# A change to a kernel

A Trainium2 kernel in raw Bass. Each change is traced through the code before it is run; then its result is given, and at the end why.

## The inputs

From the reference program:

~~~python
D_MODEL = 1024
BATCH = 1
SEQ = 256
DEPTH = 2
N_MIXERS = 4
N_MEM = 256
EPS = 1e-6
NEG = -1e30
D_FF = ((8 * D_MODEL // 3 + 255) // 256) * 256
POOL_WINDOWS = (2, 4, 8, 16)
POOL_GROUP = D_MODEL // len(POOL_WINDOWS)
NSA_HEADS = 16
NSA_KV_HEADS = 4
NSA_HEAD_DIM = D_MODEL // NSA_HEADS
NSA_CMP_BLOCK = 32
NSA_CMP_STRIDE = 16
NSA_SEL_BLOCK = 64
NSA_N_SELECT = 16
NSA_WINDOW = 512
NSA_CMP_HIDDEN = 4 * NSA_HEAD_DIM
NSA_Q_BLOCK = 64
NSA_KV_WIDTH = NSA_KV_HEADS * NSA_HEAD_DIM
NSA_FORCE = 1e4
NSA_IN_WIDTH = D_MODEL + 6 * NSA_KV_WIDTH + 3 * NSA_HEADS
GLA_HEADS = 4
GLA_DK = D_MODEL // 2 // GLA_HEADS
GLA_DV = D_MODEL // GLA_HEADS
GLA_GATE_RANK = 16
GLA_TAU = 16.0
GLA_CHUNK = 64
GLA_IN_WIDTH = 2 * GLA_HEADS * GLA_DK + 2 * GLA_HEADS * GLA_DV + GLA_GATE_RANK
CONV_WIDTH = 31
XATTN_HEADS = 4
XATTN_HEAD_DIM = D_MODEL // XATTN_HEADS
F32 = jnp.float32
DEPTH_2 = 1
HEAD_DIM = 64
DIFF_HEADS = 4
DIFF_V_DIM = 2 * HEAD_DIM
DSA_HEADS = 4
DSA_LATENT = 128
def setup_inputs(seed=0):
    out = dict(first_inputs(seed))
    for name, value in second_inputs(seed + 1).items():
        if name != "x":
            out[name + "_2"] = value
    return out
def setup_inputs(seed=0):
    import zlib
    import numpy as np
    out = dict(_drawn_inputs(seed))
    spreads = {}
    factors = {'ffn1_norm': 3.989,
     'mix_norm': 3.039,
     'xattn_norm': 8.0,
     'mem_norm': 8.0,
     'ffn2_norm': 5.268,
     'pool_b': 2.711,
     'norm_mix_2': 4.531,
     'gate_b_2': 8.0,
     'diff_lambda_2': 6.101,
     'diff_subln_2': 8.0,
     'dsa_kv_norm_2': 8.0,
     'norm_mlp_2': 3.582}
    for name, (base, spread) in spreads.items():
        noise = np.random.default_rng([zlib.crc32(name.encode()), seed]).standard_normal(out[name].shape)
        drawn = base * np.exp(spread * noise) if base else spread * noise
        out[name] = __import__('jax').numpy.asarray(drawn.astype(out[name].dtype))
    for name, factor in factors.items():
        out[name] = (out[name] * factor).astype(out[name].dtype)
    return out
~~~

## The kernel

This version passes the check below. Parts that the changes do not touch are left out, as marked.

~~~python
import math
from contextlib import ExitStack
import numpy as np
import concourse.bass as bass
from concourse import mybir
F32 = mybir.dt.float32
F32R = mybir.dt.float32r
ALU = mybir.AluOpType
ACT = mybir.ActivationFunctionType
AX = mybir.AxisListType.X
P = 128
D = 1024
S = 256
T = S // P
KD = D // P
# ... lines 16 to 19 left out
BIG = 3.0e38
# ... lines 21 to 23 left out
N_CMP, CMP_BLOCK, CMP_STRIDE, CMP_HID = 15, 32, 16, 256
COLS = dict(aq=0, ak=512, av=1024, bq=1536, bkv=2048, biq=2176, bik=2432, biw=2464,
            cq=2472, ck=2728, cv=2984, g=3240)
N_BUCKETS, MAX_DISTANCE = 32, 128
# ... lines 28 to 30 left out
C_IDENT, C_FLIP, C_CAUSAL, C_CMP, C_VIS = 0, 128, 256, 512, 544
C_HOT, C_BAND, C_END = 546, 930, 930 + 4 * 384
def constant_table():
# ... lines 34 to 45 left out
    half = N_BUCKETS // 2
    nf = np.maximum(dist, 1).astype(np.float32)
    large = half + (np.log(nf / np.float32(half)) / np.float32(math.log(MAX_DISTANCE / half))
                    * np.float32(N_BUCKETS - half)).astype(np.int32)
    bucket = np.where(dist < half, dist, np.minimum(large, N_BUCKETS - 1))
    bucket = np.where(dist < 0, N_BUCKETS, bucket)
    c[bucket, C_HOT + np.arange(384)] = 1.0
    for w, win in enumerate(POOL_WINDOWS):
        for tile, to in ((0, np.arange(S)), (1, np.arange(P, S))):
# ... lines 55 to 73 left out
def build(nc, A, out):
    ds = bass.ds
    with ExitStack() as ctx:
# ... lines 77 to 85 left out
        aT_hi = sb("aT_hi", [P, KD, S], F32R)
        aT_lo = sb("aT_lo", [P, KD, S], F32R)
        hs = sb("hs", [P, T, 512])
        hT_hi = sb("hT_hi", [P, 4, S], F32R)
        hT_lo = sb("hT_lo", [P, 4, S], F32R)
        gain = sb("gain", [P, 2, D])
        cst = sb("cst", [P, C_HOT])
        area = sb("area", [P, 14000])
        zero = sb("zero", [P, 512], F32R)
        small = sb("small", [P, 68])
        ps = ctx.enter_context(nc.psum_tensor("ps", [P, 8, 512], F32))
        ident = cst[:, C_IDENT:C_IDENT + 128]
        ssq, rstd = small[:, 0:2], small[:, 4:6]
        minus_half = small[:, 6:8]
        col_ss, col_var = small[:, 64:66], small[:, 66:68]
        nmx, den, rec = small[:, 8:14], small[:, 14:20], small[:, 20:26]
# ... lines 102 to 122 left out
        scored, maxed, exped, weighed = sem("scored"), sem("maxed"), sem("exped"), sem("weighed")
        probs_turned, probs_kept, pv_done = sem("probs_turned"), sem("probs_kept"), sem("pv_done")
        o_hi, o_kept = sem("o_hi"), sem("o_kept")
        cmp_scored, cmp_centred, cmp_exped, cmp_weighed = (sem(f"cmp_{n}") for n in ("scored", "centred", "exped", "weighed"))
        cmp_turned, cmp_kept = sem("cmp_turned"), sem("cmp_kept")
        cmp_hid_turned, cmp_hid_kept = sem("cmp_hid_turned"), sem("cmp_hid_kept")
        pos_in, w2_in, gelu_made, cmp_made = (sem(n) for n in ("pos_in", "w2_in", "gelu_made", "cmp_made"))
# ... lines 130 to 142 left out
        qT = area[:, 4096:6144].rearrange("p (k s) -> p k s", k=KD)
# ... lines 144 to 147 left out
        xnf = xn[:, :, :].rearrange("p t n -> p (t n)")
        hsf = hs[:, :, :].rearrange("p t n -> p (t n)")
        Pb = [xnf[:, 512 * b:512 * b + 512] for b in range(4)]
        nmx4, den4, rec4 = small[:, 26:34], small[:, 34:42], small[:, 42:50]
        cross_P = [xnf[:, 256 * b:256 * b + 256] for b in range(4)]
        cross_bank = (2, 3, 6, 7)
        spare = gain[:, 1, :]
        ksT = area[:, 6144:7168].rearrange("p (g s) -> p g s", g=4)
        kwT = area[:, 7168:8192].rearrange("p (g s) -> p g s", g=4)
# ... lines 157 to 160 left out
        nsaP = [area[:, 9344 + 2048 * b:11392 + 2048 * b].rearrange("p (r n) -> p r n", r=4) for b in range(2)]
        nsaPc = [a.rearrange("p (r n) -> p r n", r=4) for a in (area[:, 13440:13952], hsf[:, 512:1024])]
        cmpP = hsf[:, 0:512].rearrange("p (t h n) -> p t h n", t=T, h=NSA_H)[:, :, :, 0:N_CMP]
        cmp_max, cmp_rec = (spare[:, c:c + 32].rearrange("p (t h) -> p t h", t=T) for c in (320, 352))
# ... lines 165 to 171 stand in the diff
        vcmp = spare[0:15, 64:320]
        aTf_hi = aT_hi[:, :, :].rearrange("p k s -> p (k s)")
        aTf_lo = aT_lo[:, :, :].rearrange("p k s -> p (k s)")
        yT = area[:, 0:2048].rearrange("p (k s) -> p k s", k=KD)
# ... lines 176 to 193 left out
        oA = hsf.rearrange("p (t h e) -> p t h e", t=T, h=4)
        PTd = hsf.rearrange("p (h m q) -> p h m q", h=4, m=2)
# ... lines 196 to 198 left out
        Ps = [xnf[:, 256 * b:256 * b + 256] for b in range(4)]
        moba_bias = gain[:, 0, :].rearrange("p (h k) -> p h k", h=4)
        dsa_bias = (xnf[:, 1056:1568].rearrange("p (h k) -> p h k", h=4), bias)
# ... lines 202 to 204 left out
        lat_ss, lat_rstd = small[:, 8:10], small[:, 10:12]
# ... lines 206 to 211 left out
        o_lat, score_part = xnf[:, 1056:1568], xnf[:, 1568:1824]
# ... lines 213 to 218 left out
        work = [xnf[:, 1056:1184], xnf[:, 1184:1440]]
        top8 = [xnf[:, 1824:1832], xnf[:, 1960:1968]]
        subln, kv_gain = xnf[:, 1568:1696], xnf[:, 1832:1960]
# ... lines 222 to 226 left out
        ada_bias = (area[:, 8192:9216], hsf)
        ones = area[:, 13872:14000]
        ssw, root_in, root_out = small[:, 2:4], small[:, 8:12], small[:, 12:16]
# ... lines 230 to 232 left out
        neg_lam, lam2 = small[:, 60:61], small[:, 58:60]
        ss8, var8, rstd8, minus_half8 = (small[:, c:c + 8] for c in (26, 34, 42, 50))
# ... lines 235 to 279 left out
        def _(sp):
# ... lines 281 to 444 left out
            sp.dma_start(cst[:, :], A["constants"][:, 0:C_HOT]).then_inc(const_in, 16)
# ... lines 446 to 453 left out
        def _(pool):
# ... lines 455 to 469 left out
            def load_skew(b):
                pool.dma_start(skew, bass.AP(dist_dram.tensor, 4 * 384 * b, [[1, P], [384, 4], [1, S]])).then_inc(skew_in, 16)
# ... lines 472 to 484 left out
            class Pool:
# ... lines 486 to 591 left out
                def sparse_inputs(self):
# ... lines 593 to 603 left out
                    pool.tensor_tensor(dsa_bias[0], bias[:, :, P:S], sel[0].to_broadcast([P, 4, P]), ALU.add).then_inc(masked, 1)
# ... lines 605 to 618 left out
            pool.memset(minus_half, -0.5).then_inc(pool_step, 1)
# ... lines 620 to 623 left out
        def _(act):
# ... lines 625 to 686 left out
            class Act:
# ... lines 688 to 749 left out
                def ffn(self, w_in, w_out, mem=False, last=False):
# ... lines 751 to 796 left out
                    act.activation(hT_hi[:, 2:4, P:S], hid[:, 1], ACT.Copy).then_inc(hT_hi_made, 1)
# ... lines 798 to 813 left out
                def head(self):
                    stages.next()
                    fresh[0] = False
                    for t in range(T):
                        if t == 0:
                            act.wait_ge(x_half, 2 * x_updates.n - 1)
                            act.activation(hsf, x[:, t, :], ACT.Square, accum_out=ssq[:, t:t + 1]).then_inc(squared, 1)
                        act.wait_ge(squared, c_sq.next())
                        if t:
                            act.wait_ge(x_half, 2 * x_updates.n)
                            act.activation(hsf, x[:, t, :], ACT.Square, accum_out=ssq[:, t:t + 1]).then_inc(squared, 1)
                            act.wait_ge(squared, c_sq.next())
                        act.wait_ge(x_weighed, t + 1)
                        act.activation(hsf, xn[:, t, :], ACT.Square, accum_out=ssw[:, t:t + 1], scale=1.0 / 32).then_inc(squared, 1)
# ... lines 828 to 835 left out
                def query(self, l):
                    enter()
                    def evac(c, b):
                        if c == 0:
                            return act.activation(hs[:, 0, :], ps[:, b, :], ACT.Copy)
                        return act.activation(qT[:, 4:6, :], ps[:, b, :], ACT.Copy, scale=1.0 / 16)
                    def keep_q(c):
                        if c == 0:
                            act.wait_ge(q_turned, l + 1)
                            act.activation(qT[:, 0:2, :], ps[:, half_of_banks(chunk_no.n - 1), :], ACT.Copy, scale=1.0 / 16)\
# ... lines 846 to 848 left out
                def cross_exps(self, u):
                    b = 2 * (u % 4)
                    act.wait_ge(maxed, units.n + u + 1)
                    if u >= 4:
                        act.wait_ge(probs_turned, units.n + u - 3)
                    act.activation(cross_P[u % 4], ps[:, cross_bank[u % 4], 0:S], ACT.Exp, bias=nmx4[:, b:b + 1],
                                   accum_out=den4[:, b:b + 1]).then_inc(exped, 1)
                def cross(self, l):
                    enter()
                    of_values = half_of_banks(chunk_no.n - 1)
                    def keep(u):
                        h, t = u // 2, u % 2
                        act.wait_ge(probs_turned, units.n + u + 1)
                        if h >= 2:
                            act.wait_ge(pv_done, groups.n + h - 1)
                        act.activation(PTc(h)[:, :, t * P:(t + 1) * P],
                                       ps[:, 4 - of_values + u % 2, 0:S].rearrange("p (m q) -> p m q", m=2),
# ... lines 866 to 904 left out
                def nsa_inputs(self):
                    enter()
                    def evac(c, b):
                        if c in (1, 2):
                            return act.activation(qT[:, 4 * c - 4:4 * c - 2, :], ps[:, b, :], ACT.Copy, scale=0.125)
                        if c in (3, 4):
                            return act.drain()
                        if c in (5, 6):
                            return act.activation((ksT, kwT)[c - 5][:, 0:2, :], ps[:, b, :], ACT.Copy)
# ... lines 914 to 924 left out
                def nsa_compress(self):
# ... lines 926 to 929 left out
                    for v in range(2):
                        if v == 0:
                            split(0)
                        done.next(2 * v)
                        act.wait_ge(consumed[2 * v + 1], done.next(2 * v + 1))
                        act.activation(hid_rows[v], ps[0:4 * N_CMP, 4 + v, 0:CMP_HID],
# ... lines 936 to 945 stand in the diff
                    def exps(u):
                        U, t, b = units.n + u, u // 4 % 2, 2 * (u % 4)
                        w = P * (t + 1)
                        act.wait_ge(maxed, U + 1)
                        for j, (c, n) in enumerate(((0, w), (w, w))):
                            last = act.activation(Pb[u % 4][:, c:c + n], Pb[u % 4][:, c:c + n], ACT.Exp, scale=-1.0,
                                                  bias=nmx4[:, b + j:b + j + 1], accum_out=den4[:, b + j:b + j + 1])
                        last.then_inc(exped, 1)
                    def keep(u):
                        gi, t, r = u // 4, u // 4 % 2, u % 4
                        act.wait_ge(probs_turned, units.n + u + 1)
# ... lines 957 to 965 left out
                    def keep_cmp(gi):
                        act.wait_ge(cmp_turned, gi + 1)
                        if gi >= 2:
# ... lines 969 to 980 stand in the diff
                            exps(u + 3)
                        if u % 4 == 2:
                            keep_cmp(u // 4)
# ... lines 984 to 989 left out
                def wide_inputs(self):
                    enter()
                    def evac(c, b):
# ... lines 993 to 1001 left out
                        at = slice(512 * max(c - 1, 0), 512 * max(c - 1, 0) + 512)
                        act.wait_ge(dve_evac, chunk_no.n + 1)
                        return act.activation(bgate[:, :, at], bgate[:, :, at], ACT.Sigmoid)
                    def rectify(c):
                        if c == 7:
                            act.wait_ge(lam_summed, 2)
                            act.activation(lam2, lam2, ACT.Exp).then_inc(lam_made, 1)
# ... lines 1009 to 1022 left out
                def exps(self, u, segs, U, depth=2):
                    b = 2 * (u % depth)
                    act.wait_ge(maxed, U + 1)
                    for j, (c, n) in enumerate(segs):
                        last = act.activation(Pb[u % depth][:, c:c + n], Pb[u % depth][:, c:c + n], ACT.Exp, scale=-1.0,
                                              bias=nmx[:, b + j:b + j + 1], accum_out=den[:, b + j:b + j + 1])
                    last.then_inc(exped, 1)
                def diff(self):
                    enter()
                    def exps(u):
                        w = P * (u % 2 + 1)
                        self.exps(u, ((0, w), (w, w)), units.n + u, depth=3)
                    def keep(u):
                        w = P * (u % 2 + 1)
                        act.wait_ge(probs_turned, units.n + u + 1)
# ... lines 1038 to 1043 left out
                    act.activation(small[:, 62:63], minus_half[:, 0:1], ACT.Exp)
                    exps(0)
                    exps(1)
                    for u in range(8):
                        keep(u)
                        if u + 2 < 8:
                            exps(u + 2)
# ... lines 1051 to 1077 left out
                def sparse_exps(self, u):
                    w = sparse_unit(u)[3]
                    act.wait_ge(maxed, units.n + u + 1)
                    act.activation(Ps[u % 4][:, 0:w], Ps[u % 4][:, 0:w], ACT.Exp, scale=-1.0, bias=nmx[:, u % 4:u % 4 + 1],
                                   accum_out=den[:, u % 4:u % 4 + 1]).then_inc(exped, 1)
                def sparse(self):
# ... lines 1084 to 1086 left out
                    def keep(u):
                        kind, h, t, w = sparse_unit(u)
                        act.wait_ge(probs_turned, units.n + u + 1)
# ... lines 1090 to 1132 left out
                def mlp(self):
# ... lines 1134 to 1164 left out
                    act.activation(hT_hi[:, :, P:S], hid[:, 1], ACT.Copy).then_inc(hT_hi_made, 1)
# ... lines 1166 to 1178 left out
        def _(dve):
# ... lines 1180 to 1199 left out
            def split_half(slot, part):
                if part == 0:
                    dve.wait_ge(hi_ready[slot], uses.next(slot))
                half = slice(1024 * part, 1024 * part + 1024)
# ... lines 1204 to 1261 left out
            class Dve:
# ... lines 1263 to 1313 left out
                def weigh_tile(self, m, t, src, to, modulate=False):
                    dve.wait_ge(rstd_made, 2 * m + t + 1)
                    for c, done_with in enumerate((cols_normed, rows_normed)):
                        half = slice(512 * c, 512 * c + 512)
# ... lines 1318 to 1344 left out
                def ffn(self, w_in, w_out, mem=False, last=False):
# ... lines 1346 to 1408 left out
                    dve.tensor_tensor(hT_lo[:, 2:4, P:S], hid[:, 1], hT_hi[:, 2:4, P:S], ALU.subtract).then_inc(hT_made, 1)
# ... lines 1410 to 1440 left out
                def head(self):
                    stages.next()
                    dve.wait_ge(mod_kept, 4)
                    for t in range(T):
                        dve.wait_ge(rstd_made, 20 + 2 * (t + 1))
                        for c, done_with in enumerate((cols_normed, rows_normed)):
                            half = slice(512 * c, 512 * c + 512)
                            step(dve.scalar_tensor_tensor(out=xn[:, t, half], in0=x[:, t, half], scalar=root_out[:, 2 * t + 1:2 * t + 2],
                                                          in1=gain[:, 1, half], op0=ALU.mult, op1=ALU.mult))
                            dve.tensor_tensor(xn[:, t, half], xn[:, t, half], mod[:, half], ALU.add).then_inc(done_with, 1)
# ... lines 1451 to 1459 left out
                def pool(self):
                    stages.next()
                    def add(t):
                        y = hsf.rearrange("p (c n) -> p c n", c=2)
                        step(dve.tensor_tensor(y, ps[:, 4 + 2 * t:6 + 2 * t, :], pool_s.rearrange("p (c n) -> p c n", c=2), ALU.mult))
                        dve.tensor_tensor(x[:, t, :], x[:, t, :], hsf, ALU.add).then_inc(x_half, 1)
# ... lines 1466 to 1473 left out
                def query(self, l):
                    enter()
                    def evac(c, b):
                        if c == 0:
                            return dve.tensor_copy(hs[:, 1, :], ps[:, b + 1, :])
                        return dve.tensor_scalar(qT[:, 6:8, :], ps[:, b + 1, :].rearrange("p (k n) -> p k n", k=2),
                                                 1.0 / 16, None, ALU.mult)
                    def keep_q(c):
                        if c == 0:
                            dve.wait_ge(q_turned, l + 1)
                            dve.tensor_scalar(qT[:, 2:4, :], ps[:, half_of_banks(chunk_no.n - 1) + 1, :].rearrange("p (k n) -> p k n", k=2),
# ... lines 1485 to 1488 left out
                def cross_top(self, u):
                    dve.wait_ge(scored, units.n + u + 1)
                    dve.tensor_reduce(nmx4[:, 2 * (u % 4):2 * (u % 4) + 1], ps[:, cross_bank[u % 4], 0:S], AX.X, ALU.max, negate=True)                       .then_inc(maxed, 1)
# ... lines 1492 to 1550 left out
                def nsa_inputs(self):
                    enter()
                    def evac(c, b):
                        if c in (1, 2):
                            return dve.tensor_scalar(qT[:, 4 * c - 2:4 * c, :],
                                                     ps[:, b + 1, :].rearrange("p (k n) -> p k n", k=2), 0.125, None, ALU.mult)
                        if c in (3, 4):
# ... lines 1558 to 1560 left out
                            for g in range(4):
                                for a in range(2):
                                    half = slice(64 * a, 64 * a + 64)
                                    src = ps[half, b + g // 2, 256 * (g % 2) + a:256 * (g % 2) + a + 255]
                                    win = bass.AP(src.tensor, src.offset, [list(src.ap[0]), [2, 16], [16, N_CMP]])
                                    last = dve.tensor_tensor(blk[half, v, :, g, :], win,
                                                             posT[half, 16 * v:16 * v + 16].unsqueeze(2)
                                                             .to_broadcast([64, 16, N_CMP]), ALU.add)
                            return last
                        if c in (5, 6):
                            return dve.tensor_copy((ksT, kwT)[c - 5][:, 2:4, :], ps[:, b + 1, :])
# ... lines 1572 to 1575 left out
                    def split_first(c):
                        if c == 5:
                            dve.wait_ge(blk_hi, 1)
                            dve.tensor_tensor(first_lo[:, 0:960], area[:, 9344:10304], first_hi[:, 0:960], ALU.subtract)\
# ... lines 1580 to 1585 stand in the diff
                    dve.wait_ge(aT_hi_made, c_turned.next())
                    dve.tensor_tensor(aTf_lo[:, 960:1920], area[:, 10304:11264], aTf_hi[:, 960:1920], ALU.subtract).then_inc(aT_made, 1)
                    for s in (2, 3, 0, 1):
                        split(s)
                    for v in range(2):
                        done.next(2 * v)
# ... lines 1592 to 1613 stand in the diff
                        dve.wait_ge(exped, units.n + u + 1)
                        step(dve.reciprocal(rec4[:, b:b + 2], den4[:, b:b + 2]))
                        for j in range(2):
                            p = Pb[u % 4][:, w * j:w * j + w]
# ... lines 1618 to 1620 left out
                    def out_lo(gi):
                        g, t = gi // 2, gi % 2
                        dve.wait_ge(o_hi, groups.n + gi + 1)
                        at = (slice(None), slice(2 * g, 2 * g + 2), slice(t * P, (t + 1) * P))
                        dve.tensor_tensor(aT_lo[at], ps[:, 7, 0:256].rearrange("p (j q) -> p j q", j=2),
                                          aT_hi[at], ALU.subtract).then_inc(o_kept, 1)
                    def centre_cmp():
                        mask = cst[:, C_CMP:C_CMP + 32].rearrange("p (t n) -> p t n", t=T)[:, :, 0:N_CMP]
                        dve.wait_ge(cmp_scored, 2)
                        for par in range(2):
                            scores = ps[:, 6 + par, 0:256].rearrange("p (t h n) -> p t h n", t=T, h=NSA_H // 2)[:, :, :, 0:N_CMP]
                            step(dve.tensor_tensor(cmpP[:, :, par::2, :], scores,
                                                   mask.unsqueeze(2).to_broadcast([P, T, NSA_H // 2, N_CMP]), ALU.add))
                        step(dve.tensor_reduce(cmp_max, cmpP, AX.X, ALU.max))
                        dve.tensor_tensor(cmpP, cmpP, cmp_max.unsqueeze(3).to_broadcast(every), ALU.subtract)\
                            .then_inc(cmp_centred, 1)
                    def weigh_cmp():
                        dve.wait_ge(cmp_exped, 1)
                        step(dve.tensor_reduce(cmp_rec, cmpP, AX.X, ALU.add))
                        step(dve.reciprocal(cmp_rec, cmp_rec))
# ... lines 1641 to 1654 stand in the diff
                            out_lo(u // 4 - 1)
                    out_lo(7)
                    units.next(32)
                    groups.next(8)
                    leave()
                def wide_inputs(self):
                    enter()
                    def evac(c, b):
                        if c == 1:
                            dve.tensor_copy(ikT, ps[:, b + 1, 0:S])
# ... lines 1665 to 1702 left out
                def index_sums(self, t):
# ... lines 1704 to 1718 left out
                    step(dve.tensor_tensor(wk, wk, cst[:, C_CAUSAL + S - w:C_CAUSAL + S], ALU.add))
                def index_top(self, t, rounds):
                    for _ in range(rounds):
                        step(dve.max(top8[t], work[t]))
                        step(dve.match_replace(work[t], top8[t], work[t], -BIG))
# ... lines 1724 to 1727 left out
                def diff(self):
                    enter()
                    def top(u):
                        U, h, t, b = units.n + u, u // 2, u % 2, 2 * (u % 3)
                        w = P * (t + 1)
                        dve.wait_ge(scored, U + 1)
                        if u >= 3:
                            dve.wait_ge(probs_turned, U - 2)
                        for j in range(2):
                            last = dve.tensor_tensor_reduce(Pb[u % 3][:, w * j:w * j + w], ps[:, 2 * (u % 3) + j, 0:w],
                                                            bias[:, h, S - w:S], -1.0, BIG, ALU.add, ALU.min,
                                                            nmx[:, b + j:b + j + 1])
                        last.then_inc(maxed, 1)
                    def weigh(u):
                        b, w = 2 * (u % 3), P * (u % 2 + 1)
                        p0, p1 = Pb[u % 3][:, 0:w], Pb[u % 3][:, w:2 * w]
# ... lines 1744 to 1749 left out
                    top(0)
                    top(1)
                    for u in range(8):
                        weigh(u)
                        if u + 2 < 8:
                            top(u + 2)
# ... lines 1756 to 1758 left out
                def sparse_inputs(self):
                    enter()
                    sq = xnf[:, 0:1024]
                    step(dve.tensor_tensor(sq, hsf, hsf, ALU.mult))
# ... lines 1763 to 1771 left out
                    def norm_results(c):
                        if c == 0:
                            dve.wait_ge(powered, 1)
                            o8 = hsf.rearrange("p (u e) -> p u e", u=8)
# ... lines 1776 to 1788 left out
                    def keep_keys(c):
                        if c == 1:
                            dve.wait_ge(branch_kept, 3)
                            dve.tensor_copy(kvT, ps[:, half_of_banks(chunk_no.n + 1), 0:S]).then_inc(kvT_made, 1)
# ... lines 1793 to 1796 left out
                def sparse_top(self, u):
                    kind, h, t, w = sparse_unit(u)
                    dve.wait_ge(scored, units.n + u + 1)
                    if u >= 4:
                        dve.wait_ge(probs_turned, units.n + u - 3)
# ... lines 1802 to 1806 left out
                    dve.tensor_tensor_reduce(Ps[u % 4][:, 0:w], ps[:, sparse_bank[u % 4], 0:w], b, -1.0, BIG, ALU.add, ALU.min,
                                             nmx[:, u % 4:u % 4 + 1]).then_inc(maxed, 1)
# ... lines 1809 to 1865 left out
                def mlp(self):
# ... lines 1867 to 1892 left out
                    dve.tensor_tensor(hT_lo[:, :, P:S], hid[:, 1], hT_hi[:, :, P:S], ALU.subtract).then_inc(hT_made, 1)
                    for s in range(4):
                        done.n[s] += (rounds + 1, rounds + 1, rounds - 1, rounds - 1)[s]
                    def add(t, c):
                        half = slice(512 * c, 512 * c + 512)
# ... lines 1898 to 1923 left out
        def _(pe):
# ... lines 1925 to 1936 left out
            def chunk(pair, n, outs, ready=None, between=None, rows_from=None, half=None):
# ... lines 1938 to 1942 left out
                for j, (kind, *a, o) in enumerate(outs):
                    for k in range(KD):
# ... lines 1945 to 1965 left out
                        if half and j == 0 and k == KD - 1:
                            last.then_inc(half, 1)
# ... lines 1968 to 2001 left out
            class Pe:
# ... lines 2003 to 2064 left out
                def ffn(self, w_in, w_out, mem=False, last=False):
# ... lines 2066 to 2102 left out
                    def turn(i):
                        turn_tile(i, 0, 6, S)
                        turn_tile(i, 1, 6, S).then_inc(hid_turned, 1)
# ... lines 2106 to 2166 left out
                def pool(self):
# ... lines 2168 to 2171 left out
                    for t in range(T):
                        tok = slice(t * P, (t + 1) * P)
# ... lines 2174 to 2181 left out
                def query(self, l):
# ... lines 2183 to 2185 left out
                    def turn_queries():
                        pe.wait_ge(act_evac, chunk_no.n - 1)
                        pe.wait_ge(dve_evac, chunk_no.n - 1)
                        for k in range(4):
                            for t in range(T):
                                c = S * (k % 2) + P * t
# ... lines 2192 to 2198 left out
                def cross_score(self, u):
# ... lines 2200 to 2202 left out
                    for j in range(2):
                        last = pe.matmul(ps[:, cross_bank[u % 4], 0:S], qT[:, 2 * h + j, t * P:(t + 1) * P], kT[:, 2 * h + j, :],
                                         start=j == 0, stop=j == 1)
                    last.then_inc(scored, 1)
                def cross(self, l):
                    stages.next()
                    of_values = half_of_banks(chunk_no.n - 1)
                    def turn(u):
                        U = units.n + u
                        pe.wait_ge(weighed, U + 1)
                        if u >= 2:
                            pe.wait_ge(probs_kept, U - 1)
                        for m in range(2):
                            last = pe.transpose(ps[:, 4 - of_values + u % 2, P * m:P * m + P], cross_P[u % 4][:, P * m:P * m + P], ident)
                        last.then_inc(probs_turned, 1)
                    def values(h):
# ... lines 2219 to 2221 left out
                        for j in range(2):
                            for m in range(2):
                                last = pe.matmul(ps[:, of_values + h % 2, S * j:S * j + S],
# ... lines 2225 to 2242 left out
                def project(self, w, gated=False, part=None):
# ... lines 2244 to 2266 left out
                    chunk(2, 512, rows(bank()), between={(1, 1): sums} if part == 0 else None, half=half_done)
                def nsa_inputs(self):
                    stages.next()
                    chunk(0, 512, rows(bank()), between={(0, 6): self.turn_later}, rows_from=c_turned.n - 4)
                    for c in range(6):
                        b = bank()
                        if c == 2:
                            pe.wait_ge(pos_in, 16)
                            pe.wait_ge(dve_evac, chunk_no.n - 1)
                            pe.transpose(ps[:, b + 2, 0:32], pos_rows, ident[0:32, 0:32])
# ... lines 2277 to 2282 stand in the diff
                    pe.wait_ge(act_evac, chunk_no.n - 1)
                    pe.wait_ge(dve_evac, chunk_no.n - 1)
                    for v in range(2):
                        if v:
                            pe.wait_ge(aT_made, c_turned.next())
                        hi, lo = ((first_hi, first_lo), (aTf_hi, aTf_lo))[v]
                        for j in range(16):
# ... lines 2290 to 2293 left out
                            r = slice(960 * v + 60 * j, 960 * v + 60 * j + n)
                            last = parts(ps[0:n, 4 + v, 0:CMP_HID], hi[:, r], lo[:, r], whi[:, s, c:c + CMP_HID],
                                         wlo[:, s, c:c + CMP_HID], j == 0, j == 15)
                            if j % 8 == 7:
                                last.then_inc(consumed[s], 1)
                    pe.wait_ge(act_evac, chunk_no.n)
                    pe.wait_ge(dve_evac, chunk_no.n)
# ... lines 2301 to 2334 stand in the diff
                        if u >= 2:
                            pe.wait_ge(probs_kept, U - 1)
                        for m in range(2 * (t + 1)):
                            last = pe.transpose(ps[:, 4 + u % 2, P * m:P * m + P], Pb[u % 4][:, P * m:P * m + P], ident)
                        last.then_inc(probs_turned, 1)
                    def values(gi):
# ... lines 2341 to 2345 left out
                        terms = [(vcmp[:, 64 * g:64 * g + 64], nsaPc[gi % 2][0:N_CMP])]
# ... lines 2347 to 2350 left out
                        for n, (v, probs) in enumerate(terms):
                            for half in range(2):
                                last = pe.matmul(ps[64 * half:64 * half + 64, 7, 0:256], v, probs[:, half::2, :],
                                                 start=n == 0, stop=n == len(terms) - 1, skip_group_check=True)
                        last.then_inc(pv_done, 1)
                    def turn_cmp(gi):
                        g, t = gi // 2, gi % 2
                        pe.wait_ge(cmp_weighed, 1)
                        if gi:
                            pe.wait_ge(cmp_kept, gi)
# ... lines 2361 to 2367 stand in the diff
                            last = pe.matmul(ps[:, 6 + h % 2, c:c + N_CMP], qT[half, h // 2, t * P:(t + 1) * P],
# ... lines 2369 to 2379 stand in the diff
                        turn(2 * p + 1)
                        if p % 2:
                            turn_cmp(p // 2)
                        elif p:
# ... lines 2384 to 2389 left out
                def wide_inputs(self):
                    stages.next()
                    pe.wait_ge(mod_kept, 6)
                    def index_scores(t):
                        w = P * (t + 1)
                        for h in range(8):
                            r = slice(32 * (h % 4), 32 * (h % 4) + 32)
# ... lines 2397 to 2400 left out
                    for c in range(10):
                        b = bank()
                        if c == 1:
                            chunk(2, 392, [("T", P * j, P, ps[:, b, S * j:S * j + S]) for j in range(2)]
                                  + [("T", 256, P, ps[:, b + 1, 0:S])]
# ... lines 2406 to 2419 left out
                def turn_bias(self, b):
                    pe.wait_ge(skew_in, 16 * (b + 1))
                    for j in range(2):
                        last = pe.matmul(ps[:, 6 + j, :], cst[:, C_FLIP:C_FLIP + P], skew[:, 2 * j:2 * j + 2, :],
                                         start=True, stop=True)
                    last.then_inc(bias_turned, 1)
                def diff(self):
                    enter()
                    def score(u):
                        h, t = u // 2, u % 2
                        if u >= 3:
                            pe.wait_ge(maxed, units.n + u - 2)
                        for j in range(2):
                            half = slice(64 * j, 64 * j + 64)
                            last = pe.matmul(ps[:, 2 * (u % 3) + j, 0:P * (t + 1)], aqT[half, h, t * P:(t + 1) * P],
                                             akT[half, h, 0:P * (t + 1)], start=True, stop=True)
                        last.then_inc(scored, 1)
# ... lines 2437 to 2445 left out
                    def turn(u):
# ... lines 2447 to 2450 left out
                        for m in range(u % 2 + 1):
                            last = pe.transpose(ps[:, 6, P * m:P * m + P], Pb[u % 3][:, P * m:P * m + P], ident)
                        last.then_inc(probs_turned, 1)
# ... lines 2454 to 2464 left out
                def sparse_inputs(self):
# ... lines 2466 to 2469 left out
                    def turn_results():
                        pe.wait_ge(branch_kept, 1)
                        for h in range(4):
                            for t in range(T):
                                c = S * (h % 2) + P * t
# ... lines 2475 to 2495 left out
                def sparse_score(self, u):
                    kind, h, t, w = sparse_unit(u)
                    if u >= 4:
                        pe.wait_ge(maxed, units.n + u - 3)
# ... lines 2500 to 2504 left out
                    pe.matmul(ps[:, sparse_bank[u % 4], 0:w], q, k, start=True, stop=True).then_inc(scored, 1)
                def sparse(self):
# ... lines 2507 to 2509 left out
                    def turn(u):
# ... lines 2511 to 2516 left out
                        last.then_inc(probs_turned, 1)
# ... lines 2518 to 2555 left out
                def merge(self):
                    stages.next()
                    pe.wait_ge(maxed, units.n)
# ... lines 2559 to 2698 left out
~~~

## The check

Each version is built for the chip and then run in the instruction-level simulator with its race detector on. The run must end, and the outputs must be finite and agree with the reference within bounds. A version can fail by a data race, a semaphore race, a deadlock, NaN or inf, wrong values, a read of memory that it has not written, or a refusal by the build. The simulator fills memory that was never written with NaN and refuses most reads of bytes that still belong to an earlier tile.

## Change 1, to the kernel above

~~~diff
--- before.py
+++ after.py
@@ -165,7 +165,7 @@
         pos_rows, posT = hsf[0:32, 0:128], hsf[:, 128:160]
         hidT = hsf[:, 160:400].rearrange("p (v h n) -> p v h n", v=2, h=2)
         first_hi, first_lo = (a[:, :, :].rearrange("p k s -> p (k s)") for a in (hT_hi, hT_lo))
-        hid_rows = [xnf[0:4 * N_CMP, 256 * v:256 * v + 256] for v in range(2)]
+        hid_rows = [xnf[0:4 * N_CMP, 1024 + 256 * v:1280 + 256 * v] for v in range(2)]
         w2k = hsf[:, 400:656].rearrange("p (h n) -> p h n", h=2)
         w2v = hsf[:, 656:784].rearrange("p (h n) -> p h n", h=2)
         kcT = spare[:, 0:60]
@@ -936,10 +936,11 @@
                                        ACT.Gelu_apprx_tanh).then_inc(gelu_made, 1)
                         if v == 0:
                             split(1)
+                    act.activation(small[:, 62:63], minus_half[:, 0:1], ACT.Exp)
                     act.wait_ge(cmp_made, 1)
-                    act.activation(kcT, ps[:, 2, 0:60], ACT.Copy)
+                    act.activation(kcT, ps[:, 4, 0:60], ACT.Copy)
                     act.wait_ge(cmp_made, 2)
-                    act.activation(vcmp, ps[0:15, 3, 0:256], ACT.Copy)
+                    act.activation(vcmp, ps[0:15, 5, 0:256], ACT.Copy)
                     leave()
                 def nsa_attend(self):
                     enter()
@@ -969,12 +970,11 @@
                             act.wait_ge(pv_done, groups.n + gi - 1)
                         act.activation(nsaPc[gi % 2][0:N_CMP], ps[0:N_CMP, 6, :].rearrange("p (r q) -> p r q", r=4), ACT.Copy)\
                            .then_inc(cmp_kept, 1)
-                    act.activation(small[:, 62:63], minus_half[:, 0:1], ACT.Exp)
                     exps(0)
                     exps(1)
+                    exps(2)
                     act.wait_ge(cmp_centred, 1)
                     act.activation(cmpP, cmpP, ACT.Exp).then_inc(cmp_exped, 1)
-                    exps(2)
                     for u in range(32):
                         keep(u)
                         if u + 3 < 32:
@@ -1580,6 +1580,17 @@
                                .then_inc(blk_lo, 1)
                     chunks(8, evac, range(3, 7), after=split_first)
                     leave()
+                def nsa_top(self, u):
+                    U, t, b = units.n + u, u // 4 % 2, 2 * (u % 4)
+                    w = P * (t + 1)
+                    dve.wait_ge(scored, U + 1)
+                    if u >= 4:
+                        dve.wait_ge(probs_turned, U - 3)
+                    for j in range(2):
+                        last = dve.tensor_tensor_reduce(Pb[u % 4][:, w * j:w * j + w], ps[:, u % 4, w * j:w * j + w],
+                                                        cst[:, C_CAUSAL + S - w:C_CAUSAL + S], -1.0, BIG, ALU.add, ALU.min,
+                                                        nmx4[:, b + j:b + j + 1])
+                    last.then_inc(maxed, 1)
                 def nsa_compress(self):
                     enter()
                     dve.tensor_scalar(gates[:, 0, 0:48:3], gates[:, 0, 0:48:3], cst[:, C_VIS:C_VIS + 1], None, ALU.mult)
@@ -1592,22 +1603,13 @@
                         done.next(2 * v + 1)
                     for v in range(2):
                         dve.wait_ge(cmp_hid_turned, v + 1)
-                        dve.tensor_copy(hidT[:, v], ps[:, v, 0:P].rearrange("p (h n) -> p h n", h=2)[:, :, 0:4 * N_CMP])\
+                        dve.tensor_copy(hidT[:, v], ps[:, 6 + v, 0:P].rearrange("p (h n) -> p h n", h=2)[:, :, 0:4 * N_CMP])\
                            .then_inc(cmp_hid_kept, 1)
+                    for u in range(2):
+                        self.nsa_top(u)
                     leave()
                 def nsa_attend(self):
                     enter()
-                    def top(u):
-                        U, t, b = units.n + u, u // 4 % 2, 2 * (u % 4)
-                        w = P * (t + 1)
-                        dve.wait_ge(scored, U + 1)
-                        if u >= 4:
-                            dve.wait_ge(probs_turned, U - 3)
-                        for j in range(2):
-                            last = dve.tensor_tensor_reduce(Pb[u % 4][:, w * j:w * j + w], ps[:, u % 4, w * j:w * j + w],
-                                                            cst[:, C_CAUSAL + S - w:C_CAUSAL + S], -1.0, BIG, ALU.add, ALU.min,
-                                                            nmx4[:, b + j:b + j + 1])
-                        last.then_inc(maxed, 1)
                     def weigh(u):
                         t, b = u // 4 % 2, 2 * (u % 4)
                         w, h = P * (t + 1), 4 * (u // 8) + u % 4
@@ -1641,14 +1643,13 @@
                         step(dve.tensor_tensor(cmp_rec, cmp_rec, gates[:, :, 0::3], ALU.mult))
                         dve.tensor_tensor(cmpP, cmpP, cmp_rec.unsqueeze(3).to_broadcast(every), ALU.mult).then_inc(cmp_weighed, 1)
                     every = [P, T, NSA_H, N_CMP]
-                    top(0)
-                    top(1)
-                    centre_cmp()
-                    top(2)
+                    self.nsa_top(2)
                     for u in range(32):
                         weigh(u)
                         if u + 3 < 32:
-                            top(u + 3)
+                            self.nsa_top(u + 3)
+                        if u == 0:
+                            centre_cmp()
                         if u == 1:
                             weigh_cmp()
                         if u % 4 == 2 and u > 4:
@@ -2277,6 +2278,18 @@
                         chunk(2 - 2 * (c % 2), 512, turned(b))
                     b = bank()
                     chunk(2, 48, [("N", t, 0, 256, ps[:, b + t, 0:256]) for t in range(T)])
+                def score_pair(self, p):
+                    g, t, k = p // 4, p // 2 % 2, p % 2
+                    w = P * (t + 1)
+                    if p >= 2:
+                        pe.wait_ge(maxed, units.n + 2 * p - 2)
+                    for c, keys in ((0, ksT), (w, kwT)):
+                        for e in range(2):
+                            half = slice(64 * e, 64 * e + 64)
+                            last = pe.matmul(ps[:, (2 * p + e) % 4, c:c + w], qT[half, 2 * g + k, t * P:(t + 1) * P],
+                                             keys[half, g, 0:w], start=True, stop=True)
+                            if c:
+                                last.then_inc(scored, 1)
                 def nsa_compress(self):
                     stages.next()
                     pe.wait_ge(blk_lo, 1)
@@ -2301,34 +2314,23 @@
                     for v in range(2):
                         pe.wait_ge(gelu_made, v + 1)
                         for h in range(2):
-                            last = pe.transpose(ps[:, v, 64 * h:64 * h + 60], hid_rows[v][:, P * h:P * h + P],
+                            last = pe.transpose(ps[:, 6 + v, 64 * h:64 * h + 60], hid_rows[v][:, P * h:P * h + P],
                                                 ident[0:60, 0:60])
                         last.then_inc(cmp_hid_turned, 1)
+                        self.score_pair(v)
                     pe.wait_ge(w2_in, 48)
                     pe.wait_ge(cmp_hid_kept, 1)
                     for h in range(2):
-                        last = pe.matmul(ps[:, 2, 0:60], w2k[:, h, :], hidT[:, 0, h, :], start=h == 0, stop=h == 1)
+                        last = pe.matmul(ps[:, 4, 0:60], w2k[:, h, :], hidT[:, 0, h, :], start=h == 0, stop=h == 1)
                     last.then_inc(cmp_made, 1)
                     pe.wait_ge(cmp_hid_kept, 2)
                     for g in range(4):
                         for h in range(2):
-                            last = pe.matmul(ps[0:N_CMP, 3, 64 * g:64 * g + 64], hidT[:, 1, h, N_CMP * g:N_CMP * g + N_CMP],
+                            last = pe.matmul(ps[0:N_CMP, 5, 64 * g:64 * g + 64], hidT[:, 1, h, N_CMP * g:N_CMP * g + N_CMP],
                                              w2v[:, h, :], start=h == 0, stop=h == 1)
                     last.then_inc(cmp_made, 1)
                 def nsa_attend(self):
                     enter()
-                    def score_pair(p):
-                        g, t, k = p // 4, p // 2 % 2, p % 2
-                        w = P * (t + 1)
-                        if p >= 2:
-                            pe.wait_ge(maxed, units.n + 2 * p - 2)
-                        for c, keys in ((0, ksT), (w, kwT)):
-                            for e in range(2):
-                                half = slice(64 * e, 64 * e + 64)
-                                last = pe.matmul(ps[:, (2 * p + e) % 4, c:c + w], qT[half, 2 * g + k, t * P:(t + 1) * P],
-                                                 keys[half, g, 0:w], start=True, stop=True)
-                                if c:
-                                    last.then_inc(scored, 1)
                     def turn(u):
                         U, t = units.n + u, u // 4 % 2
                         pe.wait_ge(weighed, U + 1)
@@ -2361,7 +2363,6 @@
                         for r in range(4):
                             last = pe.transpose(ps[0:N_CMP, 6, P * r:P * r + P], cmpP[:, t, 4 * g + r, :], ident)
                         last.then_inc(cmp_turned, 1)
-                    score_pair(0)
                     for t in range(T):
                         for h in range(NSA_H):
                             half, c = slice(64 * (h % 2), 64 * (h % 2) + 64), 16 * (NSA_H // 2 * t + h // 2)
@@ -2369,11 +2370,10 @@
                                              kcT[half, N_CMP * (h // 4):N_CMP * (h // 4) + N_CMP], start=True, stop=True)
                             if t == T - 1 and h >= NSA_H - 2:
                                 last.then_inc(cmp_scored, 1)
-                    score_pair(1)
                     keep_clock(8, 4)
                     for p in range(16):
                         if p + 2 < 16:
-                            score_pair(p + 2)
+                            self.score_pair(p + 2)
                         if p == 15:
                             keep_clock(4, 0)
                         turn(2 * p)
~~~

### Trace

1. The hunks, in order.
- `hid_rows` moves from `xnf` columns 0:512 to 1024:1536.
- Act `nsa_compress`: the dummy Exp on `small[:, 62:63]` is placed here; `kcT` is read from bank 4 instead of 2, `vcmp` from bank 5 instead of 3.
- Act `nsa_attend`: the dummy Exp leaves, and `exps(2)` precedes the wait on `cmp_centred`.
- DVE: `top` becomes the method `nsa_top`; `hidT` is copied from banks 6 and 7 instead of 0 and 1; `nsa_top(0)` and `nsa_top(1)` run in compress.
- DVE `nsa_attend`: opens with `nsa_top(2)`; `centre_cmp()` runs after `weigh(0)` and `nsa_top(3)`.
- PE: `score_pair` becomes a method, called after each hidden transpose; transposes go to banks 6 and 7, second-layer products to 4 and 5; the two calls in attend are removed.

2. `hid_rows` and `Pb`. `Pb[b]` is `xnf[:, 512*b : 512*b+512]`, so units 0 and 1 fill 0:1024 during compress, clear of the new `hid_rows`. `Pb[2]` is exactly 1024:1536, however. Can `nsa_top(2)` overwrite rows that PE has yet to transpose? It waits for `scored` at `units.n + 3`. The third increment comes from `score_pair(1)`, issued after both transposes on PE. The TensorE page of the Trainium skill states that matmuls start and complete in program order, and a transpose is a matmul, so both reads are over. The question closes on `dve.wait_ge(scored, U + 1)`.

3. Old contents of `xnf` 0:1024. The writers `nsa_top(0)` and `nsa_top(1)` wait for `scored` 1 and 2, which follow `gelu_made` 1 and 2 on PE, long after the normalised rows were turned for the input chunks. No printed line of compress reads 0:1024 once `hid_rows` has left. The new columns 1024:1536 receive the Gelu rows after Act's stage entry and the `consumed` wait; PE's compress products run after its input chunks, so earlier PE reads of those columns precede them.

4. Operands of the early scores. `qT`, `ksT` and `kwT` are filled by the input evacuations on Act and DVE. Before the loop PE executes `pe.wait_ge(act_evac, chunk_no.n)` and `pe.wait_ge(dve_evac, chunk_no.n)`, covering all chunks including the 48-column gate chunk. The same waits free the chunk banks. Accumulators in 4 and 5 were started while only `chunk_no.n - 1` was awaited, so the last chunk occupies the lower half, banks 0 and 1. `score_pair(0)` therefore writes banks 0 and 1 after their evacuation; `score_pair(1)` writes banks 2 and 3. With p below 2 no `maxed` wait is needed.

5. Banks 4 to 7 in compress. PE transposes v=0 into bank 6 and v=1 into bank 7. Their readers are the DVE copies after `cmp_hid_turned` 1 and 2, and PE waits `cmp_hid_kept` 2 before the value products, well before the attend scores reuse 6 and 7. Earlier uses of 6 and 7 for turning activations precede the chunks that needed those activations.
Does the product into bank 4 meet the Gelu read of bank 4? `cmp_hid_kept` 1 follows `cmp_hid_turned` 1, which follows `gelu_made` 1: closed. Bank 5 likewise waits for `cmp_hid_kept` 2, hence `gelu_made` 2. While Act reads bank 4 for `kcT`, PE writes bank 5 and DVE reads banks 0 and 1, so no bank × quadrant is shared. PE writing scores to 0 to 3 while Act reads 5 is also disjoint.

6. Accumulation and row tiles. `score_pair` alternates rows 0:64 and 64:128 but sends e=0 and e=1 to different banks, `(2*p+e)%4`. Each product has `start=True, stop=True`; the second column range clears bits, not the first range's data. The products in banks 4 and 5 also finish each group before opening the next. New neighbours, the transposes with 60 rows, go to 6 and 7. None of these products leaves two open groups in a bank.

7. Compress ordering as a loop. PE: wait `gelu_made` 1, transpose, `cmp_hid_turned` 1, score units 0 and 1; wait `gelu_made` 2, transpose, `cmp_hid_turned` 2, score units 2 and 3; then wait `cmp_hid_kept` 1 and 2. DVE: copies hid 0 and hid 1, then `nsa_top(0)` and `nsa_top(1)`. Neither wait of `nsa_top` depends on `cmp_made`, and DVE gives both `cmp_hid_kept` before them. Act makes both Gelus, runs the dummy Exp (immaterial to `lam2`, columns 58:60), then waits `cmp_made`. No cycle is formed.

8. Attend, first trips, relative to `units.n`. Act: `exps(0..2)` need `maxed` 1, 2, 3; the third comes from `nsa_top(2)`, which has no wait on the compressed branch. DVE: `weigh(0)` needs `exped` 1; `nsa_top(3)` needs `scored` 4, already given in compress; `centre_cmp` needs `cmp_scored` 2. PE supplies those right after entering, ahead of every `turn`. Act then exponentiates `cmpP` and goes to `keep(0)`.
PE at p=0: `score_pair(2)` needs `maxed` 2; `turn(0)`, `turn(1)` need `weighed` 1 and 2. DVE `weigh(1)` needs `exped` 2, given. `nsa_top(4)` needs `scored` 5 and `probs_turned` 1: both lie before `turn(1)` on PE. `weigh_cmp` needs `cmp_exped`, which Act issues before `keep(0)`. At p=1, `score_pair(3)` needs `maxed` 4, `turn(2)` needs `probs_kept` 1, and `turn_cmp(0)` needs `cmp_weighed`; DVE reaches `weigh_cmp` at u=1 without waiting for any of them.

9. Middle and last trips. At p=8 `score_pair(10)` waits `maxed` 18, from `nsa_top(17)` issued after `weigh(14)`; unchanged pacing. At p=13 the last `score_pair(15)` waits `maxed` 28. On DVE u=28 issues `nsa_top(31)`, needing `scored` 32 and `probs_turned` 28. Total `scored` is 16 pairs times 2 = 32, two pairs in compress and fourteen in attend. `maxed` totals 2+1+29 = 32. `units.next(32)` still occurs only at the end of attend, so both stages use one base.

10. Stage border and reuse. PE's cmp scores read `kcT` and `keep_clock(8, 4)` follows, apparently with bank 4 as its target, now the bank from which Act read `kcT`. Act's copy precedes `leave()`, and PE calls `enter()`, whose body is left out; it is also what orders `kcT` itself, since no semaphore for `kcT` is printed. `centre_cmp` writes `hsf` 0:512, overlapping `hidT` and `w2k`; its `cmp_scored` wait follows their PE reads. The later `turn_cmp(0)` into bank 6 waits for `cmp_weighed`, which comes after the score reads.

11. Same-engine hazards on DVE. After `nsa_top(3)`, `centre_cmp` touches banks 6 and 7 and `cmpP`, none of them written by it; its dependent operations use `step`. After its final subtraction, `weigh(1)` reads `den4`, `rec4` and `Pb[1]`, which are independent. `nsa_top` reads one tensor from PSUM and the mask from SBUF, the form already legal. `cst` was loaded long before.

12. Weighing. No suspicion survives. The riskiest new access is `nsa_top(2)` over the relocated hidden rows, closed by the `scored` wait; next comes the reuse of bank 4, which rests on stage entry, not printed. The forecast is a pass, with residual doubt over the hidden bodies of `enter` and `keep_clock`.

Verdict before the run: it passes the check (chance of passing: 88 in 100).

### Result

The version passed the check. It also gave the right result on a Trainium2 chip.

## Why change 1 passed

A near version failed with a data race:

~~~text
RaceCondition: Single-core race (core 0)
WRITE(hs) without proper synchronization with prior op WRITE(hs) that updates w2_in to 16, but this WRITE only waited on w2_in >= 0. The prior op is SDMA packets on SWDGE queue 0 (qPoolDynamic) engines 0,1,2,3,4,5,6,7,8,9,10,11,12,13,14,15 (#40 on engine 0).
Prior Instruction I-1154 :  PL DMACopy out=[dt.float32@hs_set+400:[[1024, 128], [128, 2], [1, 64]]] in=[dt.float32@in_nsa_cmp_w2_set:[[64, 128], [8192, 2], [1, 64]]] queue=qPoolDynamic mode=Copy oob_is_err=True cce_op=AluOpType.bypass single_packet=False ant_dge_precooked=False  update:S[w2_in]+=16
[cut]
~~~

From that version to this one:

~~~diff
--- before.py
+++ after.py
@@ -166,5 +166,5 @@
         hidT = hsf[:, 160:400].rearrange("p (v h n) -> p v h n", v=2, h=2)
         first_hi, first_lo = (a[:, :, :].rearrange("p k s -> p (k s)") for a in (hT_hi, hT_lo))
-        hid_rows = [hsf[0:4 * N_CMP, 512 + 256 * v:768 + 256 * v] for v in range(2)]
+        hid_rows = [xnf[0:4 * N_CMP, 1024 + 256 * v:1280 + 256 * v] for v in range(2)]
         w2k = hsf[:, 400:656].rearrange("p (h n) -> p h n", h=2)
         w2v = hsf[:, 656:784].rearrange("p (h n) -> p h n", h=2)
~~~

The riskiest placement is that of the Gelu rows. This version puts `hid_rows` at `xnf` columns 1024:1536, away from `w2k` (`hsf` 400:656) and `w2v` (656:784).

The near version's only differing line put them in `hsf`: 512:768 and 768:1024. The printed DMA writes `hs` columns 400:464 and 528:592, so its second block lies inside `hid_rows[0]`. The message names the later access only as a WRITE to `hs` that waited on `w2_in >= 0`; it is likely the Act Gelu into `hid_rows[0]`. PE's `pe.wait_ge(w2_in, 48)` comes after the transposes of those rows and does not order that write. The rule, from the message, is that two writes to the same bytes must be ordered, as by a wait on the first one's semaphore.

The new columns are exactly `Pb[2]`. `nsa_top(2)` writes into them only after `dve.wait_ge(scored, U + 1)`, whose third increment comes from `score_pair(1)`, behind both transposes on PE. The TensorE page says matmuls complete in program order. DVE has also waited for both `cmp_hid_turned` counts. The version passed the check and gave the right result on a chip.

The trace in hindsight. The forecast was right. Step 2 decided it: `Pb[2]` equals the new rows, and `scored` 3 follows both transposes.

Step 3 is false in "`scored` 1 and 2, which follow `gelu_made` 1 and 2 on PE": `score_pair(0)` gives both increments, behind `gelu_made` 1 alone. What puts `nsa_top(0)` and `nsa_top(1)` behind the second Gelu is DVE's wait for `cmp_hid_turned` 2.

Step 4's "banks 0 and 1" for the last chunk, step 5's earlier uses of 6 and 7, and step 10's `keep_clock` bank and `enter` rested on left-out lines. The pass shows no fault there in the simulator, and the chip run gave the right result. The trace did not compare the new rows with the `w2` loads; they are disjoint. Step 2's "units 0 and 1 fill 0:1024" is too wide: with `w` = 128 each unit writes 256 columns, 0:256 and 512:768, which changes nothing in the argument.

To carry over. When a scratch buffer moves in a hand-synchronised kernel, list every view of the new columns, including those a DMA fills ahead of use, and for each overlap find the wait that orders the two writers.
